# A change to a kernel

A Trainium2 kernel in raw Bass. Each change is traced through the code before it is run; then its result is given, and at the end why.

## The inputs

From the reference program:

~~~python
D_MODEL = 1024
BATCH = 1
SEQ = 512
DEPTH = 2
DEC_BATCH = 8
DEC_SEQ = 4
PAST_LEN = 2048
PAGE_SIZE = 128
MIX_WIDTH = D_MODEL
HEAD_DIM = 64
GLA_HEADS = 4
GLA_DV = (MIX_WIDTH // 2) // GLA_HEADS
GLA_DK = GLA_DV // 2
GLA_QK_W = GLA_HEADS * GLA_DK
GLA_V_W = GLA_HEADS * GLA_DV
GATE_RANK = 16
GATE_NORM = 16.0
GLA_CHUNK = 64
SWA_HEADS = (MIX_WIDTH - GLA_V_W) // HEAD_DIM
SWA_KV_HEADS = 2
SWA_GROUP = SWA_HEADS // SWA_KV_HEADS
SWA_Q_W = SWA_HEADS * HEAD_DIM
SWA_KV_W = SWA_KV_HEADS * HEAD_DIM
WINDOW = 128
ROT_DIM = HEAD_DIM // 4
ROPE_THETA = 500000.0
D_FF = 2816
EPS = 1e-6
IN_SPLITS = (GLA_QK_W, GLA_QK_W, GLA_V_W, GLA_V_W, GATE_RANK, SWA_Q_W, SWA_KV_W, SWA_KV_W)
IN_WIDTH = 2 * GLA_QK_W + 2 * GLA_V_W + GATE_RANK + SWA_Q_W + 2 * SWA_KV_W
kernel_name = 'hymba_gla_swa_macaron_step'
_drawn_inputs = setup_inputs
def setup_inputs(seed: int = 0) -> dict:
    key = jax.random.key(seed)
    ks = jax.random.split(key, 24)
    f32 = jnp.float32
    win_buf = min(WINDOW, PAST_LEN)
    def nrm(k, shape, scale):
        return jax.random.normal(k, shape, f32) * scale
    def gain(k, shape):
        return 1.0 + 0.02 * jax.random.normal(k, shape, f32)
    return {
        'x_prompt': nrm(ks[0], (BATCH, SEQ, D_MODEL), 1.0),
        'x_sample': nrm(ks[1], (DEC_BATCH, DEC_SEQ, D_MODEL), 1.0),
        'state_gla': nrm(ks[2], (DEPTH, DEC_BATCH, GLA_HEADS, GLA_DK, GLA_DV), 0.5),
        'cache_swa_k': nrm(ks[3], (DEPTH, DEC_BATCH, win_buf, SWA_KV_HEADS, HEAD_DIM), 1.0),
        'cache_swa_v': nrm(ks[4], (DEPTH, DEC_BATCH, win_buf, SWA_KV_HEADS, HEAD_DIM), 1.0),
        'norm_ffn1': gain(ks[5], (DEPTH, D_MODEL)),
        'w_ffn1_gu': nrm(ks[6], (DEPTH, D_MODEL, 2 * D_FF), D_MODEL ** -0.5),
        'w_ffn1_down': nrm(ks[7], (DEPTH, D_FF, D_MODEL), D_FF ** -0.5),
        'norm_mix': gain(ks[8], (DEPTH, D_MODEL)),
        'w_in': nrm(ks[9], (DEPTH, D_MODEL, IN_WIDTH), D_MODEL ** -0.5),
        'w_gate_up': nrm(ks[10], (DEPTH, GATE_RANK, GLA_QK_W), GATE_RANK ** -0.5),
        'b_gate': nrm(ks[11], (DEPTH, GLA_QK_W), 0.1),
        'gla_norm': gain(ks[12], (DEPTH, GLA_V_W)),
        'attn_sinks': nrm(ks[13], (DEPTH, SWA_HEADS), 0.5),
        'swa_norm': gain(ks[14], (DEPTH, SWA_Q_W)),
        'w_out': nrm(ks[15], (DEPTH, MIX_WIDTH, D_MODEL), MIX_WIDTH ** -0.5),
        'norm_ffn2': gain(ks[16], (DEPTH, D_MODEL)),
        'w_ffn2_gu': nrm(ks[17], (DEPTH, D_MODEL, 2 * D_FF), D_MODEL ** -0.5),
        'w_ffn2_down': nrm(ks[18], (DEPTH, D_FF, D_MODEL), D_FF ** -0.5),
        'norm_final': gain(ks[19], (D_MODEL,)),
    }
def setup_inputs(seed=0):
    import zlib
    import numpy as np
    out = dict(_drawn_inputs(seed))
    spreads = {}
    factors = {'norm_ffn1': 3.562,
     'gla_norm': 20.95,
     'attn_sinks': 4.601,
     'swa_norm': 12.931,
     'norm_ffn2': 6.334,
     'norm_final': 7.98}
    for name, (base, spread) in spreads.items():
        noise = np.random.default_rng([zlib.crc32(name.encode()), seed]).standard_normal(out[name].shape)
        drawn = base * np.exp(spread * noise) if base else spread * noise
        out[name] = __import__('jax').numpy.asarray(drawn.astype(out[name].dtype))
    for name, factor in factors.items():
        out[name] = (out[name] * factor).astype(out[name].dtype)
    return out
~~~

## The kernel

This version passes the check below. Parts that the changes do not touch are left out, as marked.

~~~python
from contextlib import ExitStack
import numpy as np
import concourse.bass as bass
from concourse import mybir
F32 = mybir.dt.float32
F32R = mybir.dt.float32r
I32 = mybir.dt.int32
ALU = mybir.AluOpType
ACT = mybir.ActivationFunctionType
AX_X = mybir.AxisListType.X
P = 128
D = 1024
DEPTH = 2
SEQ = 512
NB = 8
NT = 4
SAMP = NB * NT
T = SEQ + SAMP
TH = T // 2
KT = D // P
D_FF = 2816
FT = D_FF // P
WIN = 128
HD = 64
PAST = 2048
EPS = 1e-6
CHUNK = 64
NCHK = SEQ // CHUNK
NBLK = SEQ // WIN
GH = 4
DN_CH = -(-FT // KT)
CH_GU = 2 * FT
CH_FFN = CH_GU + KT * DN_CH
RING = 4
RAW = 2
IN_TILES = ["kS", "vS", "qS0", "qS1", "qS2", "qS3", "a", "kG0", "kG1", "qG0", "qG1",
            "vG0", "vG1", "vG2", "vG3", "rG0", "rG1", "rG2", "rG3"]
CH_IN = len(IN_TILES) + 1
CH_MIX = CH_IN + KT
CH_LAYER = 2 * CH_FFN + CH_MIX
CH_ALL = DEPTH * CH_LAYER + RING
assert CH_LAYER % RING == 0 and CH_IN % RING == 0
JOBS = ["kS", "vS", "qS0", "qS1", "qS2", "qS3", "a", "kG0", "z0", "kG1", "z1", "qG0", "qG1",
        "vG0", "vG1", "vG2", "vG3", "rG0", "rG1", "rG2", "squares", "rG3"] + [f"out{n}" for n in range(KT)]
UNITS = [(b, jj) for jj in range(2) for b in range(NBLK)]
def in_chunk(name):
    c = 0
    for n in IN_TILES:
        if n == name:
            return c
        c += 2 if n == "a" else 1
    raise KeyError(name)
def job_pair(i):
    return 2 if i == 2 else i % 2
def mixer_steps():
    n = len(UNITS)
    slot = {1: [("rope", 0)],
            2: [("vstr", 0), ("rope", 1), ("scan", 0)],
            3: [("rope", 2)],
            4: [("rope", 3)],
            6: [("rope", 4)],
            7: [("samp_q", 0)],
            10: [("gatef", 0), ("gatef", 1)],
            11: [("gate", 0)],
            12: [("decay", 0)],
            13: [("vtr", 0), ("keys", 0), ("gate", 1)],
            14: [("vtr", 1), ("decay", 1), ("samp_s", 0), ("nrm", n)],
            15: [("vtr", 2), ("keys", 1), ("samp_t", 0), ("kltr", 0), ("load_s0", 0)],
            16: [("samp_o", 0), ("store_kv", 0), ("kltr", 1), ("kltr", 2), ("vtr", 3),
                 ("vtr", 4), ("gs_att", 0)],
            17: [("gs_o", 0), ("att", 0), ("kv", 0), ("kv", 1)] + [("ssq", j) for j in range(4)],
            18: [("att", 1), ("o", 0), ("kv", 2), ("kv", 3), ("gs_kv", 0), ("gs_kv", 1), ("s_add", 0)],
            19: [("att", 2), ("o", 1), ("kv", 4), ("kv", 5), ("gs_kv", 2), ("gs_kv", 3)],
            20: [("s_norm", 0), ("smix", 0), ("smix", 1)],
            21: [("att", 3), ("smix", 2), ("o", 2), ("kv", 6), ("kv", 7), ("smix", 3)] +
                [("silu", j) for j in range(4)] + [("gs_kv", 4)],
            22: [("o", 3)] + [("gsq", h) for h in range(GH)] + [("gs_kv", 5), ("gs_kv", 6)],
            23: [("gss", 0), ("gs_kv", 7), ("store", 0)],
            24: [("gbc", 0), ("gbc", 1), ("gmix", 0)],
            25: [("gmix", 1), ("gbc", 2)],
            26: [("gbc", 3), ("gmix", 2)],
            27: [("gmix", 3)]}
    unit_slots = [4, 5, 6, 7, 9, 11, 12, 13, 14, 15]
    steps = [("load", 0)]
    for i, name in enumerate(JOBS):
        steps.append(("in", i))
        if i == 0:
            steps.append(("norm", 0))
        if name != "squares":
            steps.append(("evac", i))
        mine = slot.get(i, [])
        if i in unit_slots:
            u = unit_slots.index(i)
            steps += [("pv", u - 2)] * (0 <= u - 2 < n)
            steps += [x for x in mine if x[0] == "vtr"]
            steps += [("score", u)] * (0 <= u < n)
            steps += [("ptr", u - 1)] * (0 <= u - 1 < n)
            steps += [x for x in mine if x[0] in ("rope", "samp_q", "gate", "decay", "keys")]
            steps += [("nrm", u)] * (0 <= u < n)
            mine = [x for x in mine if x not in steps]
        steps += mine
    return steps
def trunk(nc, xT, stream, gains, lparams, wa2, cos_t, sin_t, swa_mask, samp_mask, gla_mask,
          glas_mask, bmask, ident_d, s0_d, kc_d, vc_d, y_d, s_p_d, kv_p_d, s_s_d, k_s_d, v_s_d):
    U = T * 4
    base = -(-nc.sbuf_base // 64) * 64
    plan = {"at": base}
    def sb(name, shape, dt=F32, at=None):
        size = int(np.prod(shape[1:])) * 4
        if at is None:
            at = plan["at"]
            plan["at"] += -(-size // 64) * 64
        return nc.alloc_sbuf_tensor_at(name, list(shape), dt, offset=at)
    ctx = ExitStack()
    with ctx:
        x = sb("x", [P, KT, T])
        h_hi = sb("h_hi", [P, KT, T], F32R)
# ... lines 118 to 124 left out
        rs = sb("rs", [P, T])
# ... lines 126 to 132 left out
        lp = sb("lp", [P, 44])
# ... lines 134 to 137 left out
        g_first = sb("g_first", [P, KT])
# ... lines 139 to 141 left out
        LG, BG, GG, SG, SK, SKS = 0, 24, 26, 30, 34, 42
        def mx(name, shape, off, dt=F32):
            assert off + int(np.prod(shape[1:])) * 4 <= 2 * FT * U, name
            return sb(name, shape, dt, at=arena + off)
# ... lines 146 to 193 left out
        ps = ctx.enter_context(nc.psum_tensor("ps", [P, 8, 512], F32))
        def pair(i):
            return ps[:, 2 * i:2 * i + 2, 0:TH]
        def halves(ap):
            return ap.rearrange("p (h n) -> p h n", h=2)
        def s_tile(u):
            return (g_buf, sq_buf)[u % 2][:, :, :].rearrange("p a n -> p (a n)")[:, 0:1024]
        def unit_rows(u):
            if u == len(UNITS):
                return [(g, slice(g * 512, g * 512 + WIN + SAMP)) for g in range(2)]
            return [(a, slice(a * 256 + (0 if UNITS[u][0] else WIN), (a + 1) * 256)) for a in range(4)]
        p_t = a_buf[:, :, :].rearrange("p a n -> p (a n)")
        def sq_tile(j):
            return (g_buf, sq_buf)[j // 2][:, j % 2, :]
        def go_out():
            return ps[:, 6, 0:4 * SAMP].rearrange("p (h b g t) -> p h b g t", h=2, b=NB, g=2)
        def mixed(k):
            hi, lo = (mixS_hi, mixS_lo) if k < 4 else (mixG_hi, mixG_lo)
            return hi[:, k % 4, :], lo[:, k % 4, :]
        def sem(name):
            return ctx.enter_context(nc.semaphore(name))
        raw_loaded = [sem(f"raw_loaded{i}") for i in range(RAW)]
        hi_ready = sem("hi_ready")
        lo_ready = sem("lo_ready")
        chunk_done = sem("chunk_done")
        gate_scaled = sem("gate_scaled")
        silu_done = sem("silu_done")
        up_used = sem("up_used")
        act_ready = sem("act_ready")
        down_used = sem("down_used")
        x_ready = sem("x_ready")
        sq_ready = sem("sq_ready")
        h_ready = sem("h_ready")
        h_step = sem("h_step")
        ssum_ready = sem("ssum_ready")
        norm_summed = sem("norm_summed")
        norm_root = sem("norm_root")
        rs_ready = sem("rs_ready")
        lp_loaded = sem("lp_loaded")
        x_loaded = [sem(f"x_loaded{n}") for n in range(KT)]
        start_loaded = sem("start_loaded")
        ones_set = sem("ones_set")
        eps_set = sem("eps_set")
        y_ready = sem("y_ready")
        y_stored = sem("y_stored")
        caches_moved = sem("caches_moved")
        mixer_left = sem("mixer_left")
        m_names = ["loaded", "s0_loaded", "stored", "kv_stored", "in_done", "in_used", "v_step", "a_step",
                   "roped", "vst_done", "vst_out", "score_done", "masked", "statted", "exped",
                   "normed", "ptr_done", "pt_out", "pv_done", "attn_out", "z_logged", "z_summed",
                   "z_exped", "kl_diff", "kl_exped", "kl_made", "kltr_done", "kl_out", "vtr_done",
                   "v_out", "ss_done", "q_set", "st_done", "st_out", "so_done", "so_out",
                   "att_done", "att_out", "kv_done", "state_made", "o_done", "o_out", "ga_done",
                   "ga_out", "go_done", "go_out", "klm_made", "gkv_done", "gkv_used", "r_silu",
                   "gsq", "gss_done", "g_root", "g_recip", "gbc_done", "ssq", "s_added", "ssum_done", "s_root", "q_paired",
                   "mix_made", "mix_high", "mix_ready", "kb_made"]
        m = {n: sem("m_" + n) for n in m_names}
        first, last = m[m_names[0]].num, m[m_names[-1]].num
        m_range = range(min(first, last), max(first, last) + 1)
        assert len(m_range) == len(m_names)
        STEPS = mixer_steps()
        def earlier(pos, step):
            return sum(x[0] == step for x in STEPS[:pos])
        B_STEPS = 2 * KT - 2
        N_LOADS = 9
        block = ctx.enter_context(nc.Block())
        @block.sync
        def _(sp):
            with sp.Fori(0, CH_ALL // RING) as i:
                for q in range(RING):
                    sp.wait_ge(lo_ready, i * RING + (q + 1 - RAW + RING))
                    sp.dma_start(w_raw[:, q % RAW, :], stream[i * RING + q]).then_inc(raw_loaded[q % RAW], 16)
            for n in range(KT):
                sp.wait_ge(y_ready, n + 1)
                sp.dma_start(y_d[:, n, :], x[:, n, :]).then_inc(y_stored, 16)
            sp.wait_ge(y_stored, KT * 16)
            sp.wait_ge(caches_moved, DEPTH * 32)
        @block.gpsimd
        def _(pool):
            pool.memset(ones[:, :], 1.0).then_inc(ones_set, 1)
            pool.sem_inc(lo_ready, RING)
            with pool.Fori(0, CH_ALL // RING) as i:
                for q in range(RING):
                    pool.wait_ge(hi_ready, i * RING + (q + 1))
                    pool.tensor_tensor(w_lo[:, q, :], w_raw[:, q % RAW, :], w_hi[:, q, :].bitcast(F32),
                                       ALU.subtract).then_inc(lo_ready, 1)
        @block.tensor
        def _(pe):
            pe.sem_inc(chunk_done, RING)
            def product(dst, slot, col, rhs_hi, rhs_lo, first, last):
                cols = slice(col, col + P)
                for w, r in ((w_hi, rhs_hi), (w_lo, rhs_hi), (w_hi, rhs_lo)):
                    for hf in range(2):
                        ins = pe.matmul(dst[:, hf, :], w[:, slot, cols], r[:, hf * TH:(hf + 1) * TH],
                                        start=first and w is w_hi and r is rhs_hi,
                                        stop=last and r is rhs_lo)
                return ins
            def model_tile(dst, chunk, slot, hb=None):
                pe.wait_ge(lo_ready, chunk + (1 + RING))
                for k in range(KT):
                    if hb is not None and k >= 5:
                        pe.wait_ge(h_ready, hb + (k + 1))
                    ins = product(dst, slot, k * P, h_hi[:, k, :], h_lo[:, k, :], k == 0, k == KT - 1)
                return ins
            def norm_sum(phase):
                pe.wait_ge(ssum_ready, phase + 1)
                square_sum(pair(3), ssum).then_inc(norm_summed, 1)
            def ffn_half(l, half):
                ch = l * CH_LAYER + half * (CH_FFN + CH_MIX)
                fb = l * (2 * FT) + half * FT
                hb = l * (3 * KT) + half * 2 * KT
                pe.wait_ge(h_ready, hb + 5)
                for q in range(4):
                    if q == 3:
                        pe.wait_ge(norm_root, l * 3 + (half * 2 + 1))
                    model_tile(pair(q), ch + q, q, hb if q == 0 else None).then_inc(chunk_done, 1)
                    if q == 0:
                        norm_sum(l * 3 + half * 2)
                with pe.Fori(1, FT // 2) as i:
                    for q in range(4):
                        pe.wait_ge(up_used if q % 2 else gate_scaled, i * 2 + (fb + (q // 2 - 1)))
                        model_tile(pair(q), i * 4 + (ch + q), q).then_inc(chunk_done, 1)
                with pe.Fori(0, KT // 4) as i:
                    for q in range(4):
                        pe.wait_ge(up_used if q % 2 else gate_scaled, fb + (FT - 1 + q // 2))
                        pe.wait_ge(down_used, i * 4 + (l * (2 * KT) + (half * KT + q + 1)))
                        for c in range(DN_CH):
                            s = (q * DN_CH + c) % RING
                            pe.wait_ge(lo_ready, i * (4 * DN_CH) + (ch + (CH_GU + q * DN_CH + c + 1 + RING)))
                            for k in range(c * KT, min(FT, (c + 1) * KT)):
                                if q == 0 and k >= FT - 4:
                                    pe.wait_ge(act_ready, fb + (k + 1))
                                ins = product(pair(q), s, (k - c * KT) * P, act_hi[:, k, :],
                                              act_lo[:, k, :], k == 0, k == FT - 1)
                            ins.then_inc(chunk_done, 1)
            def output_half(ch, half, n, dst):
                c = CH_IN + half * 4 + n // 2
                pe.wait_ge(lo_ready, ch + (c + 1 + RING))
                for k in range(4):
                    if n == 0:
                        pe.wait_ge(m["mix_ready"], half * 4 + k + 1)
                    ins = product(dst, c % RING, (n % 2 * 4 + k) * P, *mixed(half * 4 + k),
                                  k == 0, k == 3)
                ins.then_inc(chunk_done if n % 2 else m["in_done"], 1)
            def square_sum(dst, squares):
                for hf in range(2):
                    ins = pe.matmul(dst[:, hf, :], ones[:, :], squares[:, hf * TH:(hf + 1) * TH],
                                    start=True, stop=True)
                return ins
            def mixer(l):
                ch = l * CH_LAYER + CH_FFN
                hb = l * (3 * KT) + KT
                for pos, (step, i) in enumerate(STEPS):
                    if step == "in":
                        name = JOBS[i]
                        if i == 0:
                            pe.wait_ge(h_ready, hb + 6)
                        if i >= 3:
                            pe.wait_ge(m["in_used"], i - 1)
                        dst = pair(job_pair(i))
                        if name == "squares":
                            pe.wait_ge(m["s_added"], 1)
                            ins = square_sum(dst, sq_tile(0))
# ... lines 357 to 384 left out
                    elif step == "vstr":
                        pe.wait_ge(m["in_used"], 2)
                        pe.wait_ge(norm_root, l * 3 + 2)
                        for tb in range(5):
                            w = P if tb < 4 else SAMP
# ... lines 390 to 601 left out
                for n in range(KT):
                    if n >= 4:
                        pe.wait_ge(x_ready, l * (3 * KT) + (KT + n - 3))
                    output_half(ch, 1, n, pair(n % 4))
            pe.wait_ge(ones_set, 1)
            pe.wait_ge(start_loaded, 32)
            with pe.Fori(0, DEPTH) as l:
                ffn_half(l, 0)
                mixer(l)
                ffn_half(l, 1)
            pe.wait_ge(h_ready, DEPTH * 3 * KT + KT)
            norm_sum(DEPTH * 3)
        @block.scalar
        def _(act):
            def high_part(g, q):
                act.wait_ge(raw_loaded[q % RAW], g[1])
                act.wait_ge(chunk_done, g[0] + 1)
                act.activation(w_hi[:, q % RING, :], w_raw[:, q % RAW, :], ACT.Copy).then_inc(hi_ready, 1)
            def chunk(l, c, i=None, per=0):
                n, r = l * CH_LAYER + c, l * (CH_LAYER // RAW * 16) + (c // RAW + 1) * 16
                if i is not None:
                    n, r = n + i * per, r + i * (per // RAW * 16)
                return n, r
            def square(l, p, n):
                act.wait_ge(x_ready, l * (3 * KT) + (p * KT + n + 1))
                dst = ssum[:, :] if n == 0 else sq_buf[:, n % 2, :]
                act.activation(dst, x[:, n, :], ACT.Square).then_inc(sq_ready, 1)
            def root(phase):
                act.wait_ge(norm_summed, phase + 1)
                act.activation(halves(rs[:, :]), pair(3), ACT.Sqrt, bias=eps[:, :],
                               scale=1.0 / D).then_inc(norm_root, 1)
            def ffn_half(l, half):
                c0 = half * (CH_FFN + CH_MIX)
                fb = l * (2 * FT) + half * FT
                high_part(chunk(l, c0 + RING), 0)
                root(l * 3 + half * 2)
                for q in range(1, 4):
                    high_part(chunk(l, c0 + RING + q), q)
                    if q % 2:
                        silu(fb + q // 2, q // 2)
                with act.Fori(1, FT // 2) as i:
                    for q in range(4):
                        high_part(chunk(l, c0 + RING + q, i, 4), q)
                        if q % 2:
                            silu(i * 2 + (fb + q // 2), q // 2)
                for n in range(KT):
                    for c in range(DN_CH):
                        high_part(chunk(l, c0 + CH_GU + n * DN_CH + c + RING), n * DN_CH + c)
                    square(l, half * 2, n)
            def silu(f, q):
                act.wait_ge(gate_scaled, f + 1)
                act.activation(g_buf[:, q, :], g_buf[:, q, :], ACT.Silu).then_inc(silu_done, 1)
            def mixer(l):
                c0 = CH_FFN
                steps = [0]
                def link(ins):
                    steps[0] += 1
                    ins.then_inc(m["a_step"], 1)
                    act.wait_ge(m["a_step"], steps[0])
                for pos, (step, i) in enumerate(STEPS):
# ... lines 662 to 684 left out
                    elif step == "vstr":
                        act.wait_ge(m["vst_done"], 1)
                        act.activation(vs_tok[:, 0:4, :], ps[:, 6, :].rearrange("p (b n) -> p b n", b=4),
                                       ACT.Copy).then_inc(m["vst_out"], 1)
                        act.activation(vs_tok[0:SAMP, 4, :], ps[0:SAMP, 7, 0:P],
                                       ACT.Copy).then_inc(m["vst_out"], 1)
                    elif step in ("score", "samp_s"):
                        u = i if step == "score" else len(UNITS)
# ... lines 693 to 700 left out
                    elif step == "ptr":
# ... lines 702 to 705 left out
                        act.activation(p_t[:, 0:1024].rearrange("p (a n) -> p a n", a=4)[:, :, o:256],
                                       ps[:, 6:8, :].rearrange("p b n -> p (b n)")
                                       .rearrange("p (a n) -> p a n", a=4)[:, :, o:256],
                                       ACT.Copy).then_inc(m["pt_out"], 1)
                    elif step == "samp_t":
                        act.wait_ge(m["st_done"], 1)
                        act.wait_ge(m["pv_done"], len(UNITS))
                        act.activation(p_t[:, 0:256], ps[:, 6, 0:256], ACT.Copy).then_inc(m["st_out"], 1)
                        act.activation(p_t[0:SAMP, 256:512], ps[0:SAMP, 6, 256:512],
                                       ACT.Copy).then_inc(m["st_out"], 1)
                    elif step == "gatef":
                        z = (t1, shuf)[i]
# ... lines 718 to 722 left out
                    elif step == "gate":
                        act.wait_ge(m["z_summed"], i + 1)
                        act.activation((t1, shuf)[i][:, :], t3[:, :], ACT.Exp, scale=1.0 / 16)
                        act.activation((t2, t4)[i][:, :], t3[:, :], ACT.Exp, scale=-1.0 / 16).then_inc(m["z_exped"], 1)
                    elif step == "decay":
                        z = (t1, shuf)[i]
                        act.wait_ge(m["kl_diff"], i + 1)
                        act.activation(z[:, :], z[:, :], ACT.Exp, scale=1.0 / 16).then_inc(m["kl_exped"], 1)
                    elif step == "vtr":
                        act.wait_ge(m["vtr_done"], i + 1)
                        if i < 4:
                            act.activation(v_tok[:, 0:4, i * P:(i + 1) * P],
                                           ps[:, 6 if i == 3 else 7, :].rearrange("p (b n) -> p b n", b=4),
                                           ACT.Copy).then_inc(m["v_out"], 1)
                        else:
                            act.activation(v_tok[0:SAMP, 4, :], ps[0:SAMP, 7, :],
                                           ACT.Copy).then_inc(m["v_out"], 1)
                    elif step == "kltr":
                        act.wait_ge(m["kltr_done"], i + 1)
                        if i < 2:
                            act.activation(klT[:, 0:4, i * P:(i + 1) * P],
                                           ps[:, 4 + i, :].rearrange("p (b n) -> p b n", b=4),
                                           ACT.Copy).then_inc(m["kl_out"], 1)
                        else:
                            act.activation(klT[0:SAMP, 4, :], ps[0:SAMP, 4, 0:2 * P],
                                           ACT.Copy).then_inc(m["kl_out"], 1)
                    elif step == "load_s0":
                        act.wait_ge(m["ss_done"], 1)
# ... lines 751 to 761 left out
                    elif step == "s_norm":
                        act.wait_ge(m["ssum_done"], 1)
                        act.activation(halves(sq_tile(0)), pair(job_pair(JOBS.index("squares"))), ACT.Sqrt,
                                       bias=eps[:, :], scale=1.0 / (4 * P)).then_inc(m["s_root"], 1)
                    elif step == "gss":
                        act.wait_ge(m["gss_done"], 1)
                        act.activation(rt[:, 0:16], ps[:, 4, 0:16], ACT.Sqrt, bias=eps[:, :],
                                       scale=1.0 / P).then_inc(m["g_root"], 1)
                        act.activation(rt[0:SAMP, 16:20], ps[0:SAMP, 4, 16:20], ACT.Sqrt,
                                       bias=eps[0:SAMP, :], scale=1.0 / P).then_inc(m["g_root"], 1)
                    elif step in ("smix", "gmix"):
                        k = i + (4 if step == "gmix" else 0)
                        act.wait_ge(m["mix_made"], k + 1)
                        src = qS[:, i, :] if step == "smix" else a_buf[:, i % 2, :]
                        act.activation(mixed(k)[0], src, ACT.Copy).then_inc(m["mix_high"], 1)
                    elif step == "o":
                        act.wait_ge(m["o_done"], i + 1)
                        for hh in range(2):
                            ins = act.activation(
                                oG[:, hh:4:2, i * P:(i + 1) * P],
                                ps[:, 6 + hh, 0:256].rearrange("p (h n) -> p h n", h=2),
                                ACT.Copy)
                        ins.then_inc(m["o_out"], 1)
                    elif step == "gs_o":
                        act.wait_ge(m["go_done"], 1)
                        for hh in range(2):
                            ins = act.activation(oG[:, hh:4:2, SEQ:T].rearrange("p h (b t) -> p h b t", t=NT),
                                                 go_out()[:, :, :, hh, :], ACT.Copy)
                        ins.then_inc(m["go_out"], 1)
                    elif step == "store_kv":
# ... lines 792 to 804 left out
                for n in range(KT):
                    if n % 2:
                        high_part(chunk(l, c0 + CH_IN + 4 + n // 2 + RING), n // 2)
                    if n == KT - 1:
                        act.wait_ge(m["stored"], 32)
                        act.sem_inc(mixer_left, 1)
                    square(l, 1, n)
            act.dma_start(g_first[:, :], gains).then_inc(lp_loaded, 16)
            for n in range(KT):
                act.dma_start(x[:, n, :], xT[:, n, :]).then_inc(x_loaded[n], 16)
            act.dma_start(ident[:, :], ident_d).then_inc(start_loaded, 16)
            act.dma_start(bm[:, :], bmask).then_inc(start_loaded, 16)
            for n in range(KT):
                if n % 2 == 0:
                    q = n // 2
                    act.wait_ge(raw_loaded[q % RAW], (q // RAW + 1) * 16)
                    act.wait_ge(chunk_done, q + 1)
                    act.activation(w_hi[:, q, :], w_raw[:, q % RAW, :], ACT.Copy).then_inc(hi_ready, 1)
                dst = ssum[:, :] if n == 0 else sq_buf[:, n % 2, :]
                if n >= 3:
                    act.wait_ge(h_step, 2 * n - 2)
                act.wait_ge(x_loaded[n], 16)
                act.activation(dst, x[:, n, :], ACT.Square).then_inc(sq_ready, 1)
            act.wait_ge(eps_set, 1)
            with act.Fori(0, DEPTH) as l:
                act.wait_ge(h_ready, l * (3 * KT) + KT)
                act.dma_start(lp[:, :], lparams[l]).then_inc(lp_loaded, 16)
                ffn_half(l, 0)
                mixer(l)
                ffn_half(l, 1)
            root(DEPTH * 3)
        @block.vector
        def _(dve):
            def rope_swap():
                return [8 + i if i < 8 else i - 8 if i < 16 else i for i in range(32)]
            def new_h(n, gain, step, squares):
                dve.tensor_scalar(h_hi[:, n, :], x[:, n, :], gain, None, ALU.mult).then_inc(h_step, 1)
                k = n + max(n - 2, 0) + 1
                dve.wait_ge(h_step, step + k)
                dve.scalar_tensor_tensor(out=h_lo[:, n, :], in0=x[:, n, :], scalar=gain,
                                         in1=h_hi[:, n, :].bitcast(F32), op0=ALU.mult,
                                         op1=ALU.subtract).then_inc(h_ready, 1)
                if n >= 2:
                    add_square(n - 1, squares + n, h_step)
                if n == KT - 1:
                    dve.wait_ge(h_step, step + (k + 1))
                    add_square(n, squares + KT, ssum_ready)
            def add_square(n, squares, out_sem):
                dve.wait_ge(sq_ready, squares)
                dve.tensor_tensor(ssum[:, :], ssum[:, :], sq_buf[:, n % 2, :], ALU.add).then_inc(out_sem, 1)
            def scale_ready(phase):
                dve.wait_ge(norm_root, phase + 1)
                dve.reciprocal(rs[:, :], rs[:, :]).then_inc(rs_ready, 1)
            def boundary(l, p, evacuate):
                for n in range(KT):
                    evacuate(n)
                    dve.wait_ge(x_ready, l * (3 * KT) + (p * KT + n + 1))
                    if n == 0:
                        dve.wait_ge(lp_loaded, l * 16 + 32)
                    new_h(n, lp[:, LG + p * KT + n:LG + p * KT + n + 1], l * (3 * B_STEPS) + (p + 1) * B_STEPS,
                          l * (3 * KT) + (p + 1) * KT)
            def ffn_half(l, half):
                cb = l * CH_LAYER + half * (CH_FFN + CH_MIX)
                fb = l * (2 * FT) + half * FT
                scale_ready(l * 3 + half * 2)
                with dve.Fori(0, FT // 2) as i:
                    for q in range(2):
                        if q == 0:
                            dve.wait_ge(rs_ready, l * 3 + (half * 2 + 1))
                        dve.wait_ge(chunk_done, i * 4 + (cb + 2 * q + 1 + RING))
                        dve.tensor_tensor(halves(g_buf[:, q, :]), pair(2 * q), halves(rs[:, :]),
                                          ALU.mult).then_inc(gate_scaled, 1)
                        dve.wait_ge(chunk_done, i * 4 + (cb + 2 * q + 2 + RING))
                        dve.wait_ge(silu_done, i * 2 + (fb + q + 1))
                        dve.tensor_tensor(halves(act_hi[:, i * 2 + q, :]), pair(2 * q + 1),
                                          halves(g_buf[:, q, :]), ALU.mult)
                        dve.tensor_tensor(halves(a_buf[:, q, :]), pair(2 * q + 1),
                                          halves(g_buf[:, q, :]), ALU.mult).then_inc(up_used, 1)
                        dve.wait_ge(up_used, i * 2 + (fb + q + 1))
                        dve.tensor_tensor(act_lo[:, i * 2 + q, :], a_buf[:, q, :],
                                          act_hi[:, i * 2 + q, :].bitcast(F32),
                                          ALU.subtract).then_inc(act_ready, 1)
                def evacuate(n):
                    dve.wait_ge(chunk_done, cb + (CH_GU + DN_CH * (n + 1) + RING))
                    dve.scalar_tensor_tensor(out=halves(a_buf[:, n % 2, :]), in0=pair(n % 4), scalar=0.5,
                                             in1=halves(rs[:, :]), op0=ALU.mult,
                                             op1=ALU.mult).then_inc(down_used, 1)
                    dve.wait_ge(down_used, l * (2 * KT) + (half * KT + n + 1 + 4))
                    dve.tensor_tensor(x[:, n, :], x[:, n, :], a_buf[:, n % 2, :], ALU.add).then_inc(x_ready, 1)
                boundary(l, half * 2, evacuate)
            def mixer(l):
                cb = l * CH_LAYER + CH_FFN
                steps = [0]
                def link(ins):
                    steps[0] += 1
                    ins.then_inc(m["v_step"], 1)
                    dve.wait_ge(m["v_step"], steps[0])
                def stats(u, src, mask, n, w, o, sink):
                    s = s_tile(u).rearrange("p (a n) -> p a n", a=n)[:, :, o:o + w]
                    dve.scalar_tensor_tensor(out=s, in0=src, scalar=HD ** -0.5,
                                             in1=mask.unsqueeze(1).to_broadcast([P, n, w]),
                                             op0=ALU.mult, op1=ALU.add).then_inc(m["masked"], 1)
                    dve.wait_ge(m["masked"], u + 1)
                    q = st[:, u % 2, :]
                    link(dve.tensor_reduce(q[:, 0:n], s, AX_X, ALU.max, negate=True))
                    link(dve.tensor_tensor(q[:, 4:4 + n], q[:, 0:n], nsk[:, sink:sink + n], ALU.min))
                    dve.tensor_tensor(q[:, 8:8 + n], q[:, 4:4 + n], lp[:, SK + sink:SK + sink + n],
                                      ALU.add).then_inc(m["statted"], 1)
                def out_done(half, n):
                    if n % 2:
                        dve.wait_ge(chunk_done, cb + (CH_IN + half * 4 + n // 2 + 1 + RING))
                    else:
                        dve.wait_ge(m["in_done"], 2 + half * 4 + n // 2 + 1)
                def low_part(k, full):
                    dve.wait_ge(m["mix_high"], k + 1)
                    if k == 0:
                        dve.wait_ge(m["kv_stored"], 32)
                    hi, lo = mixed(k)
                    dve.tensor_tensor(lo, full, hi.bitcast(F32),
                                      ALU.subtract).then_inc(m["mix_ready"], 1)
                def klm_mask(b):
                    if b >= 2:
                        dve.wait_ge(m["gkv_done"], b - 1)
                    dve.tensor_scalar(klm[0:SAMP, b % 2, :], klT[0:SAMP, 4, :], bm[0:SAMP, b:b + 1], None,
                                      ALU.mult).then_inc(m["klm_made"], 1)
                for pos, (step, i) in enumerate(STEPS):
                    if step == "load":
# ... lines 932 to 934 left out
                    elif step == "norm":
                        scale_ready(l * 3 + 1)
                        dve.wait_ge(rs_ready, l * 3 + 2)
                    elif step == "scan":
                        link(dve.memset(ssum[:, :], 1.0))
                        link(dve.memset(ssum[:, 0:SEQ].rearrange("p (c n) -> p c n", n=CHUNK)[:, :, 0:1], 0.0))
                        link(dve.memset(ssum[:, SEQ:T].rearrange("p (c n) -> p c n", n=NT)[:, :, 0:1], 0.0))
                    elif step == "evac":
# ... lines 943 to 950 left out
                        if name[0] == "z":
                            pr = int(name[1])
                            dve.wait_ge(m["in_done"], pr + 1)
                            dve.tensor_scalar(halves((t1, shuf)[pr][:, :]), src, lp[:, BG + pr:BG + pr + 1],
                                              None, ALU.add).then_inc(m["in_used"], 1)
                            continue
                        c = in_chunk(name) + (1 if name == "a" else 0)
# ... lines 958 to 1043 left out
                    elif step == "keys":
# ... lines 1045 to 1048 left out
                        dve.wait_ge(m["kl_made"], i + 1)
                        dve.tensor_tensor(kG[:, i, :], kG[:, i, :], (t2, t4)[i][:, :], ALU.mult).then_inc(m["kb_made"], 1)
                    elif step == "kv":
                        dve.wait_ge(m["kv_done"], i + 1)
# ... lines 1053 to 1105 left out
                    elif step == "gss":
                        dve.wait_ge(m["g_root"], 2)
                        dve.reciprocal(rt[:, 0:16], rt[:, 0:16]).then_inc(m["g_recip"], 1)
                        dve.reciprocal(rt[0:SAMP, 16:20], rt[0:SAMP, 16:20]).then_inc(m["g_recip"], 1)
                    elif step == "s_add":
                        dve.wait_ge(m["ssq"], 4)
# ... lines 1112 to 1114 left out
                    elif step == "s_norm":
                        dve.wait_ge(m["s_root"], 1)
                        dve.reciprocal(sq_tile(0), sq_tile(0)).then_inc(m["in_used"], 1)
                        dve.wait_ge(m["in_used"], JOBS.index("squares") + 1)
                    elif step == "smix":
                        dve.scalar_tensor_tensor(out=qS[:, i, :], in0=qS[:, i, :],
                                                 scalar=lp[:, SG + i:SG + i + 1], in1=sq_tile(0),
                                                 op0=ALU.mult, op1=ALU.mult).then_inc(m["mix_made"], 1)
                        if i:
                            low_part(i - 1, qS[:, i - 1, :])
                        if i == 3:
                            low_part(3, qS[:, 3, :])
                    elif step == "gmix":
                        dve.wait_ge(m["gbc_done"], i + 1)
                        link(dve.scalar_tensor_tensor(out=oG[:, i, :], in0=oG[:, i, :],
                                                      scalar=lp[:, GG + i:GG + i + 1],
                                                      in1=ps[:, 4 + 2 * (i % 2):6 + 2 * (i % 2), :]
                                                      .rearrange("p b n -> p (b n)")[:, 0:T],
                                                      op0=ALU.mult, op1=ALU.mult))
                        dve.wait_ge(m["r_silu"], i + 1)
                        dve.tensor_tensor(a_buf[:, i % 2, :], oG[:, i, :], rG[:, i, :],
                                          ALU.mult).then_inc(m["mix_made"], 1)
                        if i:
                            low_part(3 + i, a_buf[:, (i - 1) % 2, :])
                        if i == GH - 1:
                            low_part(7, a_buf[:, i % 2, :])
                dve.wait_ge(m["in_used"], len(JOBS))
                def evacuate(n):
                    out_done(1, n)
                    dve.tensor_tensor(halves(x[:, n, :]), pair(n % 4), halves(x[:, n, :]),
                                      ALU.add).then_inc(x_ready, 1)
                boundary(l, 1, evacuate)
                dve.wait_ge(mixer_left, l + 1)
                link(dve.memset(st[:, 0, 0:1], 0.0))
                dve.sem_clear(m_range)
            dve.sem_inc(down_used, 4)
            dve.memset(eps[:, :], EPS).then_inc(eps_set, 1)
            dve.wait_ge(lp_loaded, 16)
            for n in range(KT):
                dve.wait_ge(x_loaded[n], 16)
                new_h(n, g_first[:, n:n + 1], 0, 0)
            with dve.Fori(0, DEPTH) as l:
                ffn_half(l, 0)
                mixer(l)
                ffn_half(l, 1)
            scale_ready(DEPTH * 3)
            dve.wait_ge(rs_ready, DEPTH * 3 + 1)
            for n in range(KT):
                g = LG + 2 * KT + n
                dve.scalar_tensor_tensor(out=x[:, n, :], in0=x[:, n, :], scalar=lp[:, g:g + 1],
                                         in1=rs[:, :], op0=ALU.mult, op1=ALU.mult).then_inc(y_ready, 1)
def constants():
    half = HD // 8
    inv = np.power(np.float32(500000.0), -np.arange(half, dtype=np.float32) * np.float32(2.0 / (2 * half)))
    pos = np.concatenate([np.arange(SEQ), np.tile(PAST + np.arange(NT), NB)]).astype(np.float32)
    ang = (pos[:, None] * inv[None, :].astype(np.float32)).astype(np.float32).T
    cos_t, sin_t = np.ones((2, HD, T), np.float32), np.zeros((2, HD, T), np.float32)
    cos_t[:, 0:half], cos_t[:, half:2 * half] = np.cos(ang), np.cos(ang)
    sin_t[:, 0:half], sin_t[:, half:2 * half] = -np.sin(ang), np.sin(ang)
    q, k = np.arange(P)[:, None], np.arange(P)[None, :]
    low = np.float32(-1e30)
    swa = np.where(np.concatenate([k > q, k <= q], 1), np.float32(0), low)
    b, t = np.arange(P)[:, None] // 16, np.arange(P)[:, None] % NT
    new = np.arange(SAMP)[None, :]
    samp = np.where(np.concatenate([k > t, (new // NT == b) & (new % NT <= t)], 1), np.float32(0), low)
    gla = ((q <= k) & (q // CHUNK == k // CHUNK)).astype(np.int32)
    glas = ((q // NT == new // NT) & (q <= new)).astype(np.int32)
    bm = (q // NT == np.arange(NB)[None, :]).astype(np.float32)
    return {"cos_t": cos_t.reshape(P, T), "sin_t": sin_t.reshape(P, T), "swa_mask": swa, "samp_mask": samp,
            "gla_mask": gla, "glas_mask": glas, "bmask": bm, "ident_d": np.eye(P, dtype=np.float32)}
def weight_stream(w):
    out = np.zeros((CH_ALL, P, KT * P), np.float32)
    def gate_up(a):
        return a.reshape(KT, P, 2, FT, P).transpose(3, 2, 1, 0, 4).reshape(CH_GU, P, KT * P)
    def down(a, dst):
        a = a.reshape(FT, P, KT, P).transpose(2, 1, 0, 3).reshape(KT, P, FT * P)
        for c in range(DN_CH):
            n = min(KT * P, FT * P - c * KT * P)
            dst[c::DN_CH, :, 0:n] = a[:, :, c * KT * P:c * KT * P + n]
    def tile(a):
        return a.reshape(KT, P, -1).transpose(1, 0, 2)
    starts = {"qG": 0, "kG": 256, "vG": 512, "rG": 1024, "a": 1536, "qS": 1552, "kS": 2064, "vS": 2192}
    for l in range(DEPTH):
        o = l * CH_LAYER
        for half, n in enumerate(("1", "2")):
# ... lines 1200 to 1223 left out
def kernel(**inputs):
# ... lines 1225 to 1227 left out
    def feat(v):
        return v.reshape(-1, P).T
# ... lines 1230 to 1257 left out
    aps = {k: nc.dram_tensor(k, v.shape, mybir.dt.from_np(v.dtype), kind="ExternalInput").ap()
           for k, v in arrays.items()}
    aps |= {k: nc.dram_tensor(k, v, F32, kind="ExternalOutput").ap() for k, v in outs.items()}
# ... lines 1261 to 1273 left out
~~~

## The check

Each version is built for the chip and then run in the instruction-level simulator with its race detector on. The run must end, and the outputs must be finite and agree with the reference within bounds. A version can fail by a data race, a semaphore race, a deadlock, NaN or inf, wrong values, a read of memory that it has not written, or a refusal by the build. The simulator fills memory that was never written with NaN and refuses most reads of bytes that still belong to an earlier tile.

## Change 1, to the kernel above

~~~diff
--- before.py
+++ after.py
@@ -224,7 +224,10 @@
         x_ready = sem("x_ready")
         sq_ready = sem("sq_ready")
         h_ready = sem("h_ready")
-        h_step = sem("h_step")
+        h_high = sem("h_high")
+        sq_added = sem("sq_added")
+        y_gained = sem("y_gained")
+        rs_copied = sem("rs_copied")
         ssum_ready = sem("ssum_ready")
         norm_summed = sem("norm_summed")
         norm_root = sem("norm_root")
@@ -234,7 +237,7 @@
         start_loaded = sem("start_loaded")
         ones_set = sem("ones_set")
         eps_set = sem("eps_set")
-        y_ready = sem("y_ready")
+        y_ready = [sem(f"y_ready{n}") for n in range(KT)]
         y_stored = sem("y_stored")
         caches_moved = sem("caches_moved")
         mixer_left = sem("mixer_left")
@@ -254,7 +257,8 @@
         STEPS = mixer_steps()
         def earlier(pos, step):
             return sum(x[0] == step for x in STEPS[:pos])
-        B_STEPS = 2 * KT - 2
+        SQ_ADDS = KT - 2
+        Y_POOL = (1, 4, 7)
         N_LOADS = 9
         block = ctx.enter_context(nc.Block())
         @block.sync
@@ -264,7 +268,7 @@
                     sp.wait_ge(lo_ready, i * RING + (q + 1 - RAW + RING))
                     sp.dma_start(w_raw[:, q % RAW, :], stream[i * RING + q]).then_inc(raw_loaded[q % RAW], 16)
             for n in range(KT):
-                sp.wait_ge(y_ready, n + 1)
+                sp.wait_ge(y_ready[n], 1)
                 sp.dma_start(y_d[:, n, :], x[:, n, :]).then_inc(y_stored, 16)
             sp.wait_ge(y_stored, KT * 16)
             sp.wait_ge(caches_moved, DEPTH * 32)
@@ -277,6 +281,10 @@
                     pool.wait_ge(hi_ready, i * RING + (q + 1))
                     pool.tensor_tensor(w_lo[:, q, :], w_raw[:, q % RAW, :], w_hi[:, q, :].bitcast(F32),
                                        ALU.subtract).then_inc(lo_ready, 1)
+            pool.wait_ge(rs_ready, DEPTH * 3 + 1)
+            for n in Y_POOL:
+                pool.wait_ge(y_gained, n + 1)
+                pool.tensor_tensor(x[:, n, :], x[:, n, :], rs[:, :], ALU.mult).then_inc(y_ready[n], 1)
         @block.tensor
         def _(pe):
             pe.sem_inc(chunk_done, RING)
@@ -291,7 +299,7 @@
             def model_tile(dst, chunk, slot, hb=None):
                 pe.wait_ge(lo_ready, chunk + (1 + RING))
                 for k in range(KT):
-                    if hb is not None and k >= 5:
+                    if hb is not None:
                         pe.wait_ge(h_ready, hb + (k + 1))
                     ins = product(dst, slot, k * P, h_hi[:, k, :], h_lo[:, k, :], k == 0, k == KT - 1)
                 return ins
@@ -302,8 +310,10 @@
                 ch = l * CH_LAYER + half * (CH_FFN + CH_MIX)
                 fb = l * (2 * FT) + half * FT
                 hb = l * (3 * KT) + half * 2 * KT
-                pe.wait_ge(h_ready, hb + 5)
+                pe.wait_ge(h_ready, hb + (5 if half else 1))
                 for q in range(4):
+                    if half == 0:
+                        pe.wait_ge(down_used, l * (2 * KT) + (q + 1))
                     if q == 3:
                         pe.wait_ge(norm_root, l * 3 + (half * 2 + 1))
                     model_tile(pair(q), ch + q, q, hb if q == 0 else None).then_inc(chunk_done, 1)
@@ -624,8 +634,11 @@
                 return n, r
             def square(l, p, n):
                 act.wait_ge(x_ready, l * (3 * KT) + (p * KT + n + 1))
+                high_h(n, lp[:, LG + p * KT + n:LG + p * KT + n + 1])
                 dst = ssum[:, :] if n == 0 else sq_buf[:, n % 2, :]
                 act.activation(dst, x[:, n, :], ACT.Square).then_inc(sq_ready, 1)
+            def high_h(n, gain):
+                act.activation(h_hi[:, n, :], x[:, n, :], ACT.Copy, scale=gain).then_inc(h_high, 1)
             def root(phase):
                 act.wait_ge(norm_summed, phase + 1)
                 act.activation(halves(rs[:, :]), pair(3), ACT.Sqrt, bias=eps[:, :],
@@ -821,33 +834,44 @@
                     act.wait_ge(chunk_done, q + 1)
                     act.activation(w_hi[:, q, :], w_raw[:, q % RAW, :], ACT.Copy).then_inc(hi_ready, 1)
                 dst = ssum[:, :] if n == 0 else sq_buf[:, n % 2, :]
+                if n == 0:
+                    act.wait_ge(lp_loaded, 16)
                 if n >= 3:
-                    act.wait_ge(h_step, 2 * n - 2)
+                    act.wait_ge(sq_added, n - 2)
                 act.wait_ge(x_loaded[n], 16)
+                high_h(n, g_first[:, n:n + 1])
                 act.activation(dst, x[:, n, :], ACT.Square).then_inc(sq_ready, 1)
             act.wait_ge(eps_set, 1)
             with act.Fori(0, DEPTH) as l:
                 act.wait_ge(h_ready, l * (3 * KT) + KT)
                 act.dma_start(lp[:, :], lparams[l]).then_inc(lp_loaded, 16)
+                act.wait_ge(lp_loaded, l * 16 + 32)
                 ffn_half(l, 0)
                 mixer(l)
                 ffn_half(l, 1)
-            root(DEPTH * 3)
+            for n in range(KT):
+                act.wait_ge(h_ready, DEPTH * 3 * KT + n + 1)
+                if n == KT - 1:
+                    root(DEPTH * 3)
+                g = LG + 2 * KT + n
+                act.activation(x[:, n, :], x[:, n, :], ACT.Copy, scale=lp[:, g:g + 1]).then_inc(y_gained, 1)
+            act.wait_ge(rs_ready, DEPTH * 3 + 1)
+            act.activation(pair(2), halves(rs[:, :]), ACT.Copy).then_inc(rs_copied, 1)
         @block.vector
         def _(dve):
             def rope_swap():
                 return [8 + i if i < 8 else i - 8 if i < 16 else i for i in range(32)]
-            def new_h(n, gain, step, squares):
-                dve.tensor_scalar(h_hi[:, n, :], x[:, n, :], gain, None, ALU.mult).then_inc(h_step, 1)
-                k = n + max(n - 2, 0) + 1
-                dve.wait_ge(h_step, step + k)
+            def new_h(n, gain, adds, squares):
+                dve.wait_ge(h_high, squares + n + 1)
                 dve.scalar_tensor_tensor(out=h_lo[:, n, :], in0=x[:, n, :], scalar=gain,
                                          in1=h_hi[:, n, :].bitcast(F32), op0=ALU.mult,
                                          op1=ALU.subtract).then_inc(h_ready, 1)
                 if n >= 2:
-                    add_square(n - 1, squares + n, h_step)
+                    if n >= 3:
+                        dve.wait_ge(sq_added, adds + (n - 2))
+                    add_square(n - 1, squares + n, sq_added)
                 if n == KT - 1:
-                    dve.wait_ge(h_step, step + (k + 1))
+                    dve.wait_ge(sq_added, adds + (n - 1))
                     add_square(n, squares + KT, ssum_ready)
             def add_square(n, squares, out_sem):
                 dve.wait_ge(sq_ready, squares)
@@ -861,7 +885,7 @@
                     dve.wait_ge(x_ready, l * (3 * KT) + (p * KT + n + 1))
                     if n == 0:
                         dve.wait_ge(lp_loaded, l * 16 + 32)
-                    new_h(n, lp[:, LG + p * KT + n:LG + p * KT + n + 1], l * (3 * B_STEPS) + (p + 1) * B_STEPS,
+                    new_h(n, lp[:, LG + p * KT + n:LG + p * KT + n + 1], l * (3 * SQ_ADDS) + (p + 1) * SQ_ADDS,
                           l * (3 * KT) + (p + 1) * KT)
             def ffn_half(l, half):
                 cb = l * CH_LAYER + half * (CH_FFN + CH_MIX)
@@ -1149,20 +1173,20 @@
                 dve.sem_clear(m_range)
             dve.sem_inc(down_used, 4)
             dve.memset(eps[:, :], EPS).then_inc(eps_set, 1)
-            dve.wait_ge(lp_loaded, 16)
             for n in range(KT):
-                dve.wait_ge(x_loaded[n], 16)
                 new_h(n, g_first[:, n:n + 1], 0, 0)
             with dve.Fori(0, DEPTH) as l:
                 ffn_half(l, 0)
                 mixer(l)
                 ffn_half(l, 1)
-            scale_ready(DEPTH * 3)
-            dve.wait_ge(rs_ready, DEPTH * 3 + 1)
+            dve.wait_ge(norm_root, DEPTH * 3 + 1)
+            dve.reciprocal(rs[:, :], rs[:, :]).then_inc(rs_ready, 1)
+            dve.wait_ge(rs_copied, 1)
             for n in range(KT):
-                g = LG + 2 * KT + n
-                dve.scalar_tensor_tensor(out=x[:, n, :], in0=x[:, n, :], scalar=lp[:, g:g + 1],
-                                         in1=rs[:, :], op0=ALU.mult, op1=ALU.mult).then_inc(y_ready, 1)
+                if n not in Y_POOL:
+                    dve.wait_ge(y_gained, n + 1)
+                    dve.tensor_tensor(halves(x[:, n, :]), pair(2), halves(x[:, n, :]),
+                                      ALU.mult).then_inc(y_ready[n], 1)
 def constants():
     half = HD // 8
     inv = np.power(np.float32(500000.0), -np.arange(half, dtype=np.float32) * np.float32(2.0 / (2 * half)))
~~~

### Trace

1. The hunks, in order.
- Semaphores: `h_step` becomes `h_high`, `sq_added`, `y_gained`, `rs_copied`; `y_ready` becomes eight semaphores; `SQ_ADDS` = 6, `Y_POOL` = (1, 4, 7).
- SP: store n waits `y_ready[n]` >= 1.
- GpSimd: final multiply of `x[:, n, :]` by `rs` for n in `Y_POOL`.
- PE `model_tile`: waits `h_ready` for every k; `ffn_half` half 0 starts at hb + 1 and waits `down_used` per pair.
- ACT: `high_h` writes `h_hi` (F32R) with a pointer scale; new waits on `lp_loaded`, `sq_added`; a tail scales `x` in place and copies `rs` into `pair(2)` (banks 4, 5).
- DVE: `new_h` waits `h_high`, `sq_added`; prologue waits removed; tail multiplies `x` by `pair(2)`.

2. Operand legality. ACT already writes an F32R tile by `ACT.Copy` (`w_hi`). The Trainium skill, "ScalarE: Activation LUTs", allows scale as a per-partition pointer operand; `lp` and `g_first` columns are [128, 1] SBUF. Whether the builder accepts a pointer scale on Copy is not printed. The GpSimd multiply has three SBUF fp32 operands. The ACT write into `pair(2)` is fp32, 272 columns per bank. The DVE tail has one PSUM input. Net new semaphores: 3 + 7 = 10; `m_range` stays contiguous.

3. Counts of `h_high`. Boundaries: prologue, then three per layer, 8 increments each. `new_h` waits `squares + n + 1`, with `squares` = 0, then 24l + 8(p + 1): l=0, p=0, n=0 waits 9, the ninth `high_h`; l=1, p=2, n=7 waits 24 + 24 + 8 = 56, the last. One engine increments. Matches.

4. Counts of `sq_added`. n = 2..7 add squares 1..6: six increments per boundary, equal to `SQ_ADDS`. At n=3 the wait is adds + 1 (add of square 1), at n=7 adds + 5, then adds + 6 before the add of square 7. Each `ssum` add therefore waits on the previous one.

5. Prologue. Removed DVE waits: `lp_loaded` 16 and `x_loaded[n]`. ACT now waits on both before `high_h(n)`, and DVE waits `h_high` n + 1, so `g_first` and `x[n]` are landed. Square 3 overwrites `sq_buf[:, 1]`; it waits `sq_added` >= 1, the add that read square 1. Square 7 waits 5, the add of square 5. The `lp` DMA is issued after `h_ready` >= 8, so the wait for 16 cannot be filled by it. Closed.

6. Square n overwriting `sq_buf[n % 2]` at later boundaries: the add of square n − 2 sits in `new_h(n - 1)`, ahead of `evacuate(n)` on DVE, and ACT waits `x_ready` for n. This order is as before, through an increment attached to a later DVE instruction.

7. Is `h_hi[n]` overwritten by ACT while PE reads it? ACT waits `x_ready`(n), which follows `evacuate(n)` and its `chunk_done` wait on down or output chunks, issued after every matmul reading `h_hi`. The Trainium skill, "PSUM — Partial Sum Buffer", states that matmuls start and complete in program order. Closed.

8. `lp` reload. `act.wait_ge(h_ready, l * 24 + 8)` precedes the DMA; for l=1 that is 32. ACT's reads of old `lp` in `high_h(7)` complete before `h_high` 32, which DVE waits on before `h_ready` 32. ACT's new reads follow `lp_loaded` >= 16l + 32. Both directions are ordered.

9. PE starts half 0 at hb + 1. Does q overwrite a pair DVE still evacuates? `down_used` is seeded with 4, and evacuation n of phase j (j = 2l + half) brings it to 8j + n + 5. The down loop waits 16l + 8·half + 4i + q + 1; for i=1 that is 8j + q + 5, evacuation q, which is correct. The new wait is `l * (2 * KT) + (q + 1)`. For l=1 it is 17..20. The previous phase is j=1, so 8 + n + 5 = 17 gives n=4 for q=0, up to n=7 for q=3. Those are the last users of pairs 0..3. For l=0 the seed meets 1..4. Closed.

10. `norm_sum` writes `pair(3)` after q=0. For l=1 it waits `ssum_ready`, raised by the add of square 7 after evacuation 7; q=0 also waited `h_ready` hb + 8. Half 1 keeps hb + 5, so `h_lo[4]` follows evacuation 4 of `pair(0)`; the later pairs follow hb + 8. The mixer's `model_tile` calls and `kernel`, `weight_stream` are left out; extra `h_ready` waits there only add order. A deadlock? `h_ready` now needs ACT's `high_h(n)`, behind `high_part` of chunks for down n, which wait `chunk_done` of chunk CH_GU + 3n + c + 1 + RING − RING: `chunk_done` >= g + 1 with a seed of 4 means chunk g − 4, that is down chunk (n, c) itself. Down n + 4 needs only `down_used` of evacuation n, issued before `new_h(n)`; evacuation n follows `new_h(n - 1)`, which needs ACT at n − 1. Weights for down n are four chunks ahead, produced at ACT step n − 1 or n − 2. No cycle. In the mixer tail `high_part` at odd n waits output chunk n // 2, finished by `output_half` n, which for n=5 waits `x_ready` of n=1, long raised. At n=7, `stored` is waited on by ACT before `high_h(7)`, independent of DVE's boundary.

11. Tail on ACT: the in-place scale of `x[n]` waits `h_ready` 48 + n + 1, so DVE's read in `new_h(n)` is complete. Who else reads `x[n]`? ACT's own `Square` of `x[n]` in `square(1, 2, n)`. `h_ready`(n) follows `h_high`(n), which is raised by the instruction before that Square, so `h_ready` 48 + n + 1 does not prove Square n completed. For n=7, `root(6)` waits `norm_summed` 7, after the add of square 7: covered. For n=0..6, `h_ready`(n) follows the add in `new_h(n - 1)`, which waited `sq_ready` squares + n − 1, covering Squares 0..n − 2 only. Square n is uncovered by that route. It is an earlier read on the same queue, which the PSUM page gives as strict FIFO for ScalarE; for n=6 Square 6 is followed by several instructions before the write. This is a same-engine write after read, not a read after write.

12. Step 11 against the printed code: in step "gate" ACT and in `ffn_half` DVE rely on attached increments of later instructions, but that does not decide it. The data hazard warned of for these engines is a stale read of fresh output; here `high_h(7)` plus `high_part` copies lie between the earlier Square and the write. The detector's treatment of it is not printed. The same pattern holds for DVE's `x` writes after `new_h` reads, ordered there through `y_gained`.

13. Remaining tail. `root(6)` writes `rs`; its last reader, evacuation 7, precedes `norm_summed`. The reciprocal waits `norm_root` 7; `rs_ready` 7 releases GpSimd and the ACT copy. `pair(2)` was last read by evacuation 6, before `h_ready` 55. PE touches only banks 6, 7. DVE waits `rs_copied` and `y_gained` n + 1; values are x·gain·rs as before. Each store waits its own semaphore.

14. Values: `h_lo` = x·gain − `h_hi` absorbs rounding in `h_hi`.

15. Weighing. All cross-engine counts close. The riskiest new accesses are PE's early write of `pair(q)`, closed by the `down_used` wait, and ACT's in-place write of `x[n]`, closed against DVE by `h_ready`. A race report there or a builder refusal of the scaled Copy is possible; a pass is the forecast.

Verdict before the run: it passes the check (chance of passing: 62 in 100).

### Result

The version passed the check. It also gave the right result on a Trainium2 chip.

## Why change 1 passed

A near version failed with a data race:

~~~text
PsumBankConflict: PSUM bank conflict (core 0): DVE READ(ps) and the earlier Activation READ(ps) both use PSUM bank 6, partitions 0-31, and nothing orders them: the earlier instruction is Activation instruction #809 and engine DVE is only synchronized with Activation instructions through #806.
Prior Instruction I-5576 : ACT Activation wait:S[rs_ready]>=7 out=[dt.float32@rs_57_set:[[544, 128], [1, 544]]] in=[dt.float32@ps_set+3072:[[4096, 128], [512, 2], [1, 272]], 0, 1, 0] func=ActivationFunctionType.Copy  update:S[rs_copied]++1
[cut]
~~~

From that version to this one:

~~~diff
--- before.py
+++ after.py
@@ -282,5 +282,5 @@
                     pool.tensor_tensor(w_lo[:, q, :], w_raw[:, q % RAW, :], w_hi[:, q, :].bitcast(F32),
                                        ALU.subtract).then_inc(lo_ready, 1)
-            pool.wait_ge(rs_copied, 1)
+            pool.wait_ge(rs_ready, DEPTH * 3 + 1)
             for n in Y_POOL:
                 pool.wait_ge(y_gained, n + 1)
@@ -851,12 +851,11 @@
                 ffn_half(l, 1)
             for n in range(KT):
-                if n == 3:
-                    act.wait_ge(h_ready, DEPTH * 3 * KT + KT)
-                if n == 6:
+                act.wait_ge(h_ready, DEPTH * 3 * KT + n + 1)
+                if n == KT - 1:
                     root(DEPTH * 3)
                 g = LG + 2 * KT + n
                 act.activation(x[:, n, :], x[:, n, :], ACT.Copy, scale=lp[:, g:g + 1]).then_inc(y_gained, 1)
             act.wait_ge(rs_ready, DEPTH * 3 + 1)
-            act.activation(halves(rs[:, :]), pair(3), ACT.Copy).then_inc(rs_copied, 1)
+            act.activation(pair(2), halves(rs[:, :]), ACT.Copy).then_inc(rs_copied, 1)
         @block.vector
         def _(dve):
@@ -1182,10 +1181,10 @@
                 ffn_half(l, 1)
             dve.wait_ge(norm_root, DEPTH * 3 + 1)
-            dve.reciprocal(pair(3), halves(rs[:, :])).then_inc(rs_ready, 1)
-            dve.wait_ge(rs_ready, DEPTH * 3 + 1)
+            dve.reciprocal(rs[:, :], rs[:, :]).then_inc(rs_ready, 1)
+            dve.wait_ge(rs_copied, 1)
             for n in range(KT):
                 if n not in Y_POOL:
                     dve.wait_ge(y_gained, n + 1)
-                    dve.tensor_tensor(halves(x[:, n, :]), pair(3), halves(x[:, n, :]),
+                    dve.tensor_tensor(halves(x[:, n, :]), pair(2), halves(x[:, n, :]),
                                       ALU.mult).then_inc(y_ready[n], 1)
 def constants():
~~~

The near version broke in the new tail, where the final `rs` is handed over through PSUM. The Trainium skill, "PSUM — Partial Sum Buffer", states that two engines on one bank and quadrant at once collide, a read against a read included; the message enforces the same rule.

In the near version DVE wrote the reciprocal into `pair(3)`, ACT copied it out with `act.activation(halves(rs[:, :]), pair(3), ACT.Copy)`, and DVE read `pair(3)` after `dve.wait_ge(rs_ready, DEPTH * 3 + 1)`, its own increment, and `y_gained` waits, whose increments come from ACT instructions before that copy. Both engines were released by `rs_ready` >= 7. The message names that copy: I-5576, input `ps_set+3072` = 6 × 512, bank 6, updating `rs_copied`. The message is cut before it prints the DVE read, but the copy waits for `rs_ready` >= 7, and after the reciprocal that raises it the only DVE instructions left are the tail multiplies, which read `pair(3)`.

In this version the reciprocal stays in SBUF and ACT writes `pair(2)`, banks 4 and 5. `dve.wait_ge(rs_copied, 1)` holds every tail DVE read of those banks until the copy completes, and ACT does not touch them again. DVE's earlier read of `pair(2)`, evacuation 6, precedes the reciprocal that raises `rs_ready` to 7, which ACT waits on. GpSimd reads only SBUF `rs`. No chip run of the near version is shown.

The trace in hindsight. The forecast was right. Step 13 decided it by citing the `rs_copied` wait, though step 15 ranked other accesses riskier and no step stated the bank rule. Step 11 is false in "covering Squares 0..n − 2 only": `new_h(n - 1)` waits `sq_ready` squares + n − 1 only for n ≥ 3, so for n ≤ 2 no Square of that boundary is covered by that route. Step 6 has the same limit: `new_h(n - 1)` holds the add of square n − 2 only for n ≥ 3. Step 7 is false in naming only `chunk_done`: at the mixer boundary `out_done` waits `m["in_done"]` for even n, which an output matmul also raises, so the conclusion stands. Step 10 rested on left-out mixer lines; steps 2 and 12 left builder and detector behaviour open. The result: the pointer-scaled Copy builds, the in-place write of `x[:, n, :]` drew no race report, and the chip run was correct.

To carry over. When a change passes a value through PSUM to a second engine, list every engine access to that bank, reads included, and check that each later engine waits, directly or through other waits, on an increment attached to the other engine's access or to a later compute instruction or drain of that engine, rather than only on a semaphore that releases both.
